# A change to a kernel

A Trainium2 kernel in Tile. Each change is traced through the code before it is run; then its result is given, and at the end why.

## The reference

~~~python
import numpy as np
def setup_inputs():
    batch, heads, seq, dim = 8, 8, 512, 64
    return {
        "q": np.random.randn(batch, heads, seq, dim).astype(np.float32),
        "k": np.random.randn(batch, heads, seq, dim).astype(np.float32),
    }
def reference(q: np.ndarray, k: np.ndarray) -> np.ndarray:
    scale = 1.0 / np.sqrt(q.shape[-1])
    return (np.einsum('bhqd,bhkd->bhqk', q, k) * scale).astype(np.float32)
import numpy as _np_drawn
_drawn = setup_inputs
def setup_inputs():
    _np_drawn.random.seed(56809997)
    return _drawn()
~~~

## The kernel

This version passes the check below.

~~~python
from contextlib import ExitStack
import concourse.bass as bass
import concourse.tile as tile
from concourse import bass_utils, mybir
from concourse._compat import with_exitstack
from concourse.masks import make_identity
@with_exitstack
def kernel_body(
    ctx: ExitStack,
    tc: tile.TileContext,
    q: bass.AP,
    k: bass.AP,
    out: bass.AP,
):
    nc = tc.nc
    B, H, S, D = q.shape
    scale = 1.0 / (D ** 0.5)
    P = 128
    UNITS = B // 2
    N = H
    M = P // (2 * H)
    R = S // M
    J = R // 2
    RO = 8
    U = S // RO
    JP = J // 2
    JJ = J // RO // 2
    W = 8
    IW = W // JJ
    TILES = N // 2
    f32 = mybir.dt.float32
    bf16 = mybir.dt.bfloat16
    q_r = q.rearrange("(v b) g (m j) d -> v (b g m) (j d)", b=2, j=R)
    k_r = k.rearrange("(v b) g (m j) d -> v (b g m) (j d)", b=2, j=R)
    out_r = out.rearrange("(v b) (t x h) (u i) k -> v (b t) (h u) x (i k)", b=2, x=2, h=2, i=RO)
    consts = ctx.enter_context(tc.tile_pool(name="consts", bufs=1))
    big_pool = ctx.enter_context(tc.tile_pool(name="big", bufs=3))
    bf_pool = ctx.enter_context(tc.tile_pool(name="bf", bufs=6))
    t_pool = ctx.enter_context(tc.tile_pool(name="t", bufs=2))
    tpsum_pool = ctx.enter_context(tc.tile_pool(name="tpsum", bufs=2, space=bass.MemoryType.PSUM))
    psum_pool = ctx.enter_context(tc.tile_pool(name="psum", bufs=2, space=bass.MemoryType.PSUM))
    pinned = tc.keep_in_program_order
    n_evac = 0
    n_tp = 0
    def evacuate(dst, src):
        nonlocal n_evac
        if n_evac % 2 == 0:
            pinned(nc.scalar.mul(out=dst, in_=src, mul=scale))
        else:
            pinned(nc.vector.tensor_scalar(out=dst, in0=src, scalar1=scale, scalar2=None,
                                           op0=mybir.AluOpType.mult))
        n_evac += 1
    def half(h):
        return slice(h * D, (h + 1) * D)
    def words(ap):
        return ap.bitcast(f32)
    def load_and_cast(v):
        xf = big_pool.tile([P, 2, 2, J * D], f32, name="big")
        both = []
        for x, src in enumerate((k_r, q_r)):
            nc.sync.dma_start(out=xf[:, x], in_=src[v].rearrange("p (s c) -> p s c", s=2))
        for x in range(2):
            xb = bf_pool.tile([P, JP, 2, D, 2], bf16, name="xb")
            wide = (1, RO)[x]
            for s in range(2):
                pinned(nc.gpsimd.tensor_copy(
                    out=xb[:, :, s].rearrange("p (g i) d e -> p g e i d", i=wide),
                    in_=xf[:, x, s].rearrange("p (g e i d) -> p g e i d", e=2, i=wide, d=D)))
            both.append(words(xb.rearrange("p j s d e -> p j (s d e)")))
        return both
    def rearrange(tp, pattern, dst):
        nonlocal n_tp
        copy = (nc.vector.tensor_copy, nc.scalar.copy)[n_tp % 2]
        n_tp += 1
        for s in range(2):
            src = tp[half(s)].rearrange(pattern, n=N, h=2)
            for h in range(2):
                pinned(copy(out=dst(s, h), in_=src[:, h]))
                yield
    def transpose(v, kb, qb):
        kT = t_pool.tile([P, N, M, 2, J], bf16, name="kT")
        qz = qzs[v % 2]
        ts[v] = (kT, qz)
        kw = words(kT)
        qw = words(qz)
        for j0 in range(0, JP, W):
            tp = tpsum_pool.tile([P, W, P], f32, name="tp")
            for j in range(W):
                pinned(nc.tensor.transpose(out=tp[:, j, :], identity=identity, in_=kb[:, j0 + j]))
            yield
            yield from rearrange(tp, "d j (n h m) -> d h n m j",
                                 lambda s, h: kw[half(h), :, :, s, j0:j0 + W])
        for i0 in range(0, RO, IW):
            tp = tpsum_pool.tile([P, IW, JJ, P], f32, name="tp")
            for i in range(IW):
                for jj in range(JJ):
                    pinned(nc.tensor.transpose(out=tp[:, i, jj, :], identity=identity,
                                               in_=qb[:, RO * jj + i0 + i]))
            yield
            yield from rearrange(tp, "d i jj (n h m) -> d h i n m jj",
                                 lambda s, h: qw[half(h), i0:i0 + IW, :, h * U // 2:(h + 1) * U // 2]
                                 .rearrange("d i n (m s jj) -> d s i n m jj", s=2, jj=JJ)[:, s])
    def scores(v, t):
        kT, qz = ts[v]
        o = big_pool.tile([P, 2, RO, S], f32, name="big")
        for x in range(2):
            n = 2 * t + x
            for i in range(0, RO, 2):
                ps = psum_pool.tile([P, 2, S], f32, name="ps")
                for w in range(2):
                    pinned(nc.tensor.matmul(out=ps[:, w, :], lhsT=qz[:, i + w, n, :],
                                            rhs=kT[:, n].rearrange("d m s j -> d (m s j)"),
                                            start=True, stop=True))
                evacuate(o[:, x, i:i + 2, :], ps)
                yield
        nc.sync.dma_start(out=out_r[v, t], in_=o.rearrange("p x i k -> p x (i k)"))
    def take(steps, count):
        for _ in range(count):
            next(steps, None)
    identity = consts.tile([P, P], dtype=f32)
    make_identity(nc, identity)
    qzs = [consts.tile([P, RO, N, P], bf16, name=f"qz{n}") for n in range(2)]
    for qz in qzs:
        nc.vector.memset(qz, 0.0)
    cast = [load_and_cast(v) for v in range(UNITS)]
    ts = {}
    for _ in transpose(0, *cast[0]):
        pass
    for v in range(UNITS):
        ahead = transpose(v + 1, *cast[v + 1]) if v + 1 < UNITS else iter(())
        for t in range(TILES):
            for n, _ in enumerate(scores(v, t)):
                take(ahead, 1 if v == 0 else int(n in (0, 2, 3, 5, 6)))
        for _ in ahead:
            pass
_INS = ['q', 'k']
_OUTS = [((8, 8, 512, 512), 'float32')]
def kernel(**inputs):
    import numpy as _np
    import concourse.bacc as _bacc
    import concourse.tile as _tile
    from concourse import mybir as _mybir
    from concourse.bass_utils import run_bass_kernel_spmd as _run
    nc = _bacc.Bacc("TRN2", target_bir_lowering=False, num_devices=1)
    arrays, args = {}, []
    for name in _INS:
        a = _np.ascontiguousarray(inputs[name])
        if a.dtype.kind in "iu":
            a = a.astype(_np.int64)
        arrays[f"in_{name}_dram"] = a
        args.append(nc.dram_tensor(f"in_{name}_dram", a.shape, _mybir.dt.from_np(a.dtype), kind="ExternalInput").ap())
    for i, (shape, dtype) in enumerate(_OUTS):
        dt = _mybir.dt.from_np(_np.dtype(dtype))
        args.append(nc.dram_tensor(f"out_{i}_dram", shape, dt, kind="ExternalOutput").ap())
    with _tile.TileContext(nc) as tc:
        kernel_body(tc, *args)
    r = _run(nc, [arrays], core_ids=[0])
    got = tuple(r.results[0][f"out_{i}_dram"] for i in range(len(_OUTS)))
    return got[0]
~~~

## The check

Each version is built for the chip and then run in the instruction-level simulator with its race detector on. The run must end, and the outputs must be finite and agree with the reference within bounds. A version can fail by a data race, a semaphore race, a deadlock, NaN or inf, wrong values, a read of memory that it has not written, or a refusal by the build. The simulator fills memory that was never written with NaN and refuses most reads of bytes that still belong to an earlier tile. Tile gives a tile its slot at its first write; tiles of one tag take their slots in the order in which the code first writes them, while other ready work may be reordered; a deadlock over slots is found when the kernel is built.

## Change 1, to the kernel above

~~~diff
--- before.py
+++ after.py
@@ -1,12 +1,7 @@
-from contextlib import ExitStack
 import concourse.bass as bass
 import concourse.tile as tile
 from concourse import bass_utils, mybir
-from concourse._compat import with_exitstack
-from concourse.masks import make_identity
-@with_exitstack
 def kernel_body(
-    ctx: ExitStack,
     tc: tile.TileContext,
     q: bass.AP,
     k: bass.AP,
@@ -28,111 +23,183 @@
     W = 8
     IW = W // JJ
     TILES = N // 2
+    CHUNKS = 4
+    SLOTS = 12
+    PAIRS = RO
     f32 = mybir.dt.float32
     bf16 = mybir.dt.bfloat16
+    mult = mybir.AluOpType.mult
+    names = ["ready", "room", "moved", "zeroed", "ident", "turn", "pe_act", "pe_dve",
+             "free0", "free1", "free2", "out_act", "out_dve", "staged"]
+    sem = {name: nc.alloc_semaphore(name) for name in names}
+    load_sems = [nc.alloc_semaphore(f"load{n}") for n in range(2 * UNITS)]
+    store_sems = [nc.alloc_semaphore(f"store{n}") for n in range(3)]
+    tc.close()
+    tc.compile()
     q_r = q.rearrange("(v b) g (m j) d -> v (b g m) (j d)", b=2, j=R)
     k_r = k.rearrange("(v b) g (m j) d -> v (b g m) (j d)", b=2, j=R)
-    out_r = out.rearrange("(v b) (t x h) (u i) k -> v (b t) (h u) x (i k)", b=2, x=2, h=2, i=RO)
-    consts = ctx.enter_context(tc.tile_pool(name="consts", bufs=1))
-    big_pool = ctx.enter_context(tc.tile_pool(name="big", bufs=3))
-    bf_pool = ctx.enter_context(tc.tile_pool(name="bf", bufs=6))
-    t_pool = ctx.enter_context(tc.tile_pool(name="t", bufs=2))
-    tpsum_pool = ctx.enter_context(tc.tile_pool(name="tpsum", bufs=2, space=bass.MemoryType.PSUM))
-    psum_pool = ctx.enter_context(tc.tile_pool(name="psum", bufs=2, space=bass.MemoryType.PSUM))
-    pinned = tc.keep_in_program_order
-    n_evac = 0
-    n_tp = 0
-    def evacuate(dst, src):
-        nonlocal n_evac
-        if n_evac % 2 == 0:
-            pinned(nc.scalar.mul(out=dst, in_=src, mul=scale))
-        else:
-            pinned(nc.vector.tensor_scalar(out=dst, in0=src, scalar1=scale, scalar2=None,
-                                           op0=mybir.AluOpType.mult))
-        n_evac += 1
+    out_r = out.rearrange("(v b) (t x h) (u i) k -> (v b t) (h u) x (i k)", b=2, x=2, h=2, i=RO)
+    bigs = [nc.alloc_sbuf_tensor(f"big{n}", [P, 2, RO, S], f32)[:] for n in range(3)]
+    xb = nc.alloc_sbuf_tensor("xb", [P, SLOTS * W, 2, D, 2], bf16)[:]
+    xs = nc.alloc_sbuf_tensor("xs", [P, W, 2, D, 2], bf16)[:]
+    kT = nc.alloc_sbuf_tensor("kT", [P, 2 * N, M, 2, J], bf16)[:]
+    qz = nc.alloc_sbuf_tensor("qz", [P, 2 * N, RO, P], bf16)[:]
+    identity = nc.alloc_sbuf_tensor("identity", [P, P], f32)[:]
+    tp = nc.alloc_psum_tensor("tp", [P, W, P], f32)[:]
+    pss = [nc.alloc_psum_tensor(f"ps{n}", [P, 2, S], f32)[:] for n in range(3)]
+    def words(ap):
+        return ap.bitcast(f32)
     def half(h):
         return slice(h * D, (h + 1) * D)
-    def words(ap):
-        return ap.bitcast(f32)
-    def load_and_cast(v):
-        xf = big_pool.tile([P, 2, 2, J * D], f32, name="big")
-        both = []
+    kw = words(kT)
+    qw = words(qz)
+    xw = words(xb.rearrange("p w s d e -> p w (s d e)"))
+    xsw = words(xs.rearrange("p w s d e -> p w (s d e)"))
+    keys = kT.rearrange("p n m s j -> p n (m s j)")
+    def xf(v):
+        return bigs[v % 3].rearrange("p x i k -> p (x i k)").rearrange(
+            "p (x s c) -> p x s c", x=2, s=2)
+    for v in range(UNITS):
+        if v == 3:
+            nc.sync.wait_ge(sem["staged"], 1)
         for x, src in enumerate((k_r, q_r)):
-            nc.sync.dma_start(out=xf[:, x], in_=src[v].rearrange("p (s c) -> p s c", s=2))
+            nc.sync.dma_start(out=xf(v)[:, x], in_=src[v].rearrange("p (s c) -> p s c", s=2)
+                              ).then_inc(load_sems[2 * v + x], 16)
+    def store_buffer(g):
+        return bigs[(g + 1) % 3]
+    for g in range(4 * UNITS):
+        nc.sync.wait_ge(sem["out_act"], g + 1)
+        nc.sync.wait_ge(sem["out_dve"], g + 1)
+        nc.sync.dma_start(out=out_r[g], in_=store_buffer(g).rearrange("p x i k -> p x (i k)")
+                          ).then_inc(store_sems[g % 3], 16)
+        if g >= 2 and g + 1 < 4 * UNITS:
+            nc.sync.wait_ge(store_sems[(g - 2) % 3], 16 * ((g - 2) // 3 + 1))
+            nc.sync.sem_inc(sem["room"], 1)
+    for n in range(3):
+        nc.sync.wait_ge(store_sems[n], 16 * len(range(n, 4 * UNITS, 3)))
+    nc.gpsimd.memset(identity, 0.0).then_inc(sem["ident"], 1)
+    nc.gpsimd.wait_ge(sem["ident"], 1)
+    nc.gpsimd.affine_select(out=identity, in_=identity, compare_op=mybir.AluOpType.not_equal,
+                            fill=1.0, base=0, pattern=[[-1, P]], channel_multiplier=1
+                            ).then_inc(sem["ident"], 1)
+    def fill(c):
+        if c > CHUNKS:
+            nc.gpsimd.wait_ge(sem["turn"], c)
+        w0 = c % SLOTS * W
+        nc.gpsimd.tensor_copy(out=xs.rearrange("p w s d e -> p (w s d e)"),
+                              in_=xb[:, w0:w0 + W].rearrange("p w s d e -> p (w s d e)")
+                              ).then_inc(sem["ready"], 1)
+    for v in range(UNITS):
         for x in range(2):
-            xb = bf_pool.tile([P, JP, 2, D, 2], bf16, name="xb")
-            wide = (1, RO)[x]
+            w0 = (v * CHUNKS + 2 * x) % SLOTS * W
+            nc.gpsimd.wait_ge(load_sems[2 * v + x], 16)
+            if v == 3:
+                nc.gpsimd.wait_ge(sem["turn"], CHUNKS)
             for s in range(2):
-                pinned(nc.gpsimd.tensor_copy(
-                    out=xb[:, :, s].rearrange("p (g i) d e -> p g e i d", i=wide),
-                    in_=xf[:, x, s].rearrange("p (g e i d) -> p g e i d", e=2, i=wide, d=D)))
-            both.append(words(xb.rearrange("p j s d e -> p j (s d e)")))
-        return both
-    def rearrange(tp, pattern, dst):
-        nonlocal n_tp
-        copy = (nc.vector.tensor_copy, nc.scalar.copy)[n_tp % 2]
-        n_tp += 1
-        for s in range(2):
-            src = tp[half(s)].rearrange(pattern, n=N, h=2)
-            for h in range(2):
-                pinned(copy(out=dst(s, h), in_=src[:, h]))
-                yield
-    def transpose(v, kb, qb):
-        kT = t_pool.tile([P, N, M, 2, J], bf16, name="kT")
-        qz = qzs[v % 2]
-        ts[v] = (kT, qz)
-        kw = words(kT)
-        qw = words(qz)
-        for j0 in range(0, JP, W):
-            tp = tpsum_pool.tile([P, W, P], f32, name="tp")
-            for j in range(W):
-                pinned(nc.tensor.transpose(out=tp[:, j, :], identity=identity, in_=kb[:, j0 + j]))
-            yield
-            yield from rearrange(tp, "d j (n h m) -> d h n m j",
-                                 lambda s, h: kw[half(h), :, :, s, j0:j0 + W])
-        for i0 in range(0, RO, IW):
-            tp = tpsum_pool.tile([P, IW, JJ, P], f32, name="tp")
-            for i in range(IW):
-                for jj in range(JJ):
-                    pinned(nc.tensor.transpose(out=tp[:, i, jj, :], identity=identity,
-                                               in_=qb[:, RO * jj + i0 + i]))
-            yield
-            yield from rearrange(tp, "d i jj (n h m) -> d h i n m jj",
-                                 lambda s, h: qw[half(h), i0:i0 + IW, :, h * U // 2:(h + 1) * U // 2]
-                                 .rearrange("d i n (m s jj) -> d s i n m jj", s=2, jj=JJ)[:, s])
-    def scores(v, t):
-        kT, qz = ts[v]
-        o = big_pool.tile([P, 2, RO, S], f32, name="big")
-        for x in range(2):
-            n = 2 * t + x
-            for i in range(0, RO, 2):
-                ps = psum_pool.tile([P, 2, S], f32, name="ps")
-                for w in range(2):
-                    pinned(nc.tensor.matmul(out=ps[:, w, :], lhsT=qz[:, i + w, n, :],
-                                            rhs=kT[:, n].rearrange("d m s j -> d (m s j)"),
-                                            start=True, stop=True))
-                evacuate(o[:, x, i:i + 2, :], ps)
-                yield
-        nc.sync.dma_start(out=out_r[v, t], in_=o.rearrange("p x i k -> p x (i k)"))
-    def take(steps, count):
-        for _ in range(count):
-            next(steps, None)
-    identity = consts.tile([P, P], dtype=f32)
-    make_identity(nc, identity)
-    qzs = [consts.tile([P, RO, N, P], bf16, name=f"qz{n}") for n in range(2)]
-    for qz in qzs:
-        nc.vector.memset(qz, 0.0)
-    cast = [load_and_cast(v) for v in range(UNITS)]
-    ts = {}
-    for _ in transpose(0, *cast[0]):
-        pass
-    for v in range(UNITS):
-        ahead = transpose(v + 1, *cast[v + 1]) if v + 1 < UNITS else iter(())
-        for t in range(TILES):
-            for n, _ in enumerate(scores(v, t)):
-                take(ahead, 1 if v == 0 else int(n in (0, 2, 3, 5, 6)))
-        for _ in ahead:
-            pass
+                src = xf(v)[:, x, s]
+                dst = xb[:, w0:w0 + JP, s]
+                if x == 0:
+                    src = src.rearrange("p (j e d) -> p j e d", e=2, d=D)
+                    dst = dst.rearrange("p j d e -> p j e d")
+                else:
+                    src = src.rearrange("p (j e i d) -> p j e i d", e=2, i=RO, d=D)
+                    dst = dst.rearrange("p (i j) d e -> p j e i d", i=RO)
+                cast = nc.gpsimd.tensor_copy(out=dst, in_=src)
+                if s == 1 and v == 0:
+                    cast.then_inc(sem["ready"], 2)
+        nc.gpsimd.drain().then_inc(sem["staged" if v == 0 else "room"], 1)
+        if v in (1, 2):
+            fill(CHUNKS + v - 1)
+    for c in range(CHUNKS + 2, CHUNKS * UNITS):
+        fill(c)
+    pe = nc.tensor
+    def turn(src, dst):
+        for w in range(W):
+            ins = pe.transpose(out=dst[:, w], identity=identity, in_=src[:, w])
+        ins.then_inc(sem["turn"], 1)
+    def take(name, count=1):
+        pe.wait_ge(sem[name], count).then_inc(sem[name], -count)
+    def scores(n2, p):
+        x, i = p // 4, p % 4 * 2
+        take(f"free{p % 3}")
+        ps = pss[p % 3]
+        for w in range(2):
+            ins = pe.matmul(out=ps[:, w, :],
+                            lhsT=qz[:, bass.ds(n2 + x, 1), i + w].rearrange("p n c -> p (n c)"),
+                            rhs=keys[:, bass.ds(n2 + x, 1)].rearrange("p n c -> p (n c)"),
+                            start=True, stop=True)
+        ins.then_inc(sem["pe_dve" if p % 2 else "pe_act"], 1)
+    pe.addr_align(bass.FETCH_BLOCK_INSTRUCTIONS, max_nops=0)
+    pe.wait_ge(sem["ident"], 2)
+    first = [tp] + [ps.rearrange("p w (c k) -> p (w c) k", k=P) for ps in pss]
+    for c in range(CHUNKS):
+        take("ready")
+        turn(xw[:, c * W:(c + 1) * W], first[c])
+    take("moved", 3 * CHUNKS)
+    for n in range(3):
+        pe.sem_inc(sem[f"free{n}"], 1)
+    with pe.Fori(0, CHUNKS * (UNITS - 1)) as g:
+        take("moved", CHUNKS)
+        take("room")
+        n2 = g % (2 * TILES) * 2
+        for p in range(3):
+            scores(n2, p)
+        take("ready")
+        turn(xsw, tp)
+        for p in range(3, PAIRS):
+            scores(n2, p)
+    take("moved", CHUNKS)
+    with pe.Fori(CHUNKS * (UNITS - 1), CHUNKS * UNITS) as g:
+        take("room")
+        n2 = g % (2 * TILES) * 2
+        for p in range(PAIRS):
+            scores(n2, p)
+    def move(copy, c, s, tile_):
+        v, t = divmod(c, CHUNKS)
+        n0 = v % 2 * N
+        h0 = t % 2 * W
+        if t < 2:
+            src = tile_[half(s)].rearrange("d j (n h m) -> d h n m j", n=N, h=2)
+        else:
+            src = tile_[half(s)].rearrange("d (i jj) (n h m) -> d h i n m jj", jj=JJ, n=N, h=2)
+            h0 = t % 2 * IW
+        for h in range(2):
+            if t < 2:
+                dst = kw[half(h), n0:n0 + N, :, s, h0:h0 + W]
+            else:
+                dst = qw[half(h), n0:n0 + N, h0:h0 + IW, h * U // 2:(h + 1) * U // 2].rearrange(
+                    "d n i (m s jj) -> d s i n m jj", s=2, jj=JJ)[:, s]
+            copy(out=dst, in_=src[:, h]).then_inc(sem["moved"], 1)
+    def evacuator(engine, copy, scaled, parity, done, drained):
+        engine.addr_align(bass.FETCH_BLOCK_INSTRUCTIONS // 2, max_nops=0)
+        if parity:
+            for v in range(2):
+                engine.memset(qz[:, v * N:(v + 1) * N], 0.0).then_inc(sem["zeroed"], 1)
+        for c in range(CHUNKS):
+            engine.wait_ge(sem["turn"], c + 1)
+            if c == 2 and not parity:
+                engine.wait_ge(sem["zeroed"], 2)
+            move(copy, c, parity, first[c])
+        count = 0
+        for g in range(CHUNKS * UNITS):
+            o = store_buffer(g)
+            for p in range(parity, PAIRS, 2):
+                x, i = p // 4, p % 4 * 2
+                count += 1
+                engine.wait_ge(done, count)
+                scaled(o[:, x, i:i + 2, :], pss[p % 3]).then_inc(sem[f"free{p % 3}"], 1)
+                c = g + CHUNKS
+                if p in (1, 2) and c < CHUNKS * UNITS:
+                    engine.wait_ge(sem["turn"], c + 1)
+                    move(copy, c, parity, tp)
+            engine.drain().then_inc(drained, 1)
+    evacuator(nc.scalar, nc.scalar.copy,
+              lambda o, ps: nc.scalar.mul(out=o, in_=ps, mul=scale),
+              0, sem["pe_act"], sem["out_act"])
+    evacuator(nc.vector, nc.vector.tensor_copy,
+              lambda o, ps: nc.vector.tensor_scalar(out=o, in0=ps, scalar1=scale, scalar2=None,
+                                                    op0=mult),
+              1, sem["pe_dve"], sem["out_dve"])
 _INS = ['q', 'k']
 _OUTS = [((8, 8, 512, 512), 'float32')]
 def kernel(**inputs):
~~~

### Trace

1. The hunks in order.
 - The Tile pools, `pinned` and `make_identity` go. `tc.close(); tc.compile()` is followed by raw instructions, with 14 named semaphores, 8 load and 3 store semaphores.
 - Fixed buffers appear: `bigs` ×3, `xb`, `xs`, `kT`, `qz`, `identity`; PSUM `tp` and `pss` ×3.
 - The sync queue gets loads, stores and `room`. GpSimd gets the identity, casts and `fill`. PE gets prologue turns and two `Fori` loops. ACT and DVE get `evacuator`.

2. Space. SBUF per partition: bigs 3·32768 = 98304, xb 96·512 = 49152, xs 4096, kT 16384, qz 32768, identity 512; the sum is 201216 of about 212992 bytes. PSUM: tp 4096 plus 3·4096 = 16384 bytes, exactly 8 banks, two per tensor. Both fit, provided the closed Tile context keeps nothing, and no pool was opened in it.

3. Layout. With J=32, JP=16, JJ=2 and W=8, the k cast writes word row j, as before. The q cast writes `"p (i j) d e -> p j e i d"`, so row is 2i+jj. Chunk 2 holds i 0..3 and chunk 3 holds i 4..7, and `move` unpacks `"d (i jj) (n h m)"` with `h0 = t % 2 * IW`. That matches. `kT` slot n0+n and `n2 = g % 8 * 2` give v%2·8+2t for g=4v+t; g=5 gives 10, which is unit 1, t=1. `o[:, x, i:i+2]` with x=p//4, i=p%4·2 covers all 16 rows. Values agree with the old arithmetic.

4. Does `fill` read the right bytes after they are written? v=1 casts to rows 32..63, drains, then `fill(4)` copies rows 32..39. v=2 writes rows 64..95; `fill(5)` takes 40..47. v=3 wraps to rows 0..31 after `wait_ge(sem["turn"], CHUNKS)`, when PE has finished chunks 0..3; `fill(12)` reads rows 0..7. Each cast is followed by `nc.gpsimd.drain()` before any `fill` of that unit. Reuse of `xs`: `fill(c)` for c>4 waits `turn >= c`, so chunk c-1 has been read.

5. Are the first `ready` increments early? Only the s=1 cast carries `then_inc(sem["ready"], 2)`; the s=0 cast precedes it. The Trainium skill's GPSIMD page says each core handles its own 16 partitions and completion needs all eight cores' writes drained. Each core, in FIFO order, does s=0 before s=1, so the s=1 completion covers both casts. Counts: 2+2 for four prologue takes, then fills 4..15 for 12 loop takes.

6. `moved`. Each engine makes two copies per chunk, so a chunk gives 4; the prologue gives 16. PE does `take("moved", 3 * CHUNKS)`, 12, then the first trip takes 4. Which increments meet the 12? ACT may have given 8 and DVE 4, or 6 and 6, since the four turns do not wait on moves. What follows the 12 is only `pe.sem_inc(sem[f"free{n}"], 1)`; no matmul starts until the second take, after which all 16 have landed. Data is safe. Strictly, though, the wait at 12 can be met by varying increments, which leaves a suspicion under the semaphore check. In later trips exactly 4 are outstanding: chunk g+4 moves in trip g and the next turn comes after the take in trip g+1. Total 64 = 12 + 48 + 4.

7. `room`. GpSimd gives 3 (v=1,2,3), sync gives 13 (g=2..14), and PE takes 12+4. Can a sync increment stand in for a GpSimd one? Sync's first waits `out_act >= 3`, which needs group 2's matmuls, behind the third take, which only GpSimd could supply. No. Buffers: group 0 uses big1 after v=1's cast, group 1 uses big2, group 2 uses big0 after v=3's cast. Group 3 uses big1 after `store_sems[0] >= 16`. At g=14 the increment frees group 15; g=15 adds none.

8. Loads and stores. The v=3 load into big0 waits `staged`, raised by the drain after v=0's casts. Every load has its own semaphore. Store g+3 on the same semaphore cannot be issued before store g has landed, because of `room`. The final waits are 96, 80, 80 for 6, 5, 5 stores.

9. PSUM reuse. `free0` covers p=0 (ACT), 3 (DVE), 6 (ACT), one credit at a time; `free1` covers 1, 4, 7; `free2` covers 2, 5. The credit carries to the next g. Prologue chunks 1..3 sit in `pss` and are moved before the first score. `tp` is rewritten only after the take of `moved`. ACT reads partitions 0..63 and DVE 64..127 of tp's banks, which are different quadrants; the PSUM page allows that. Score evacuations that the two engines can have in flight together use different tensors.

10. Operand overwrite. Chunk g+4 moves into the other half of `kT` and `qz`, last read by unit v-1. The move waits a `turn` increment issued after those matmuls, and the TensorE page has matmuls complete in program order. Last prefetch: g=11 moves chunk 15, then `take("moved", CHUNKS)` precedes the tail loop.

11. Zeros. DVE memsets all of `qz` in two halves; ACT waits `zeroed >= 2` at c=2. DVE's own c=2 move overwrites zeros with no own wait. This is a write after a write on one strict FIFO queue, with moves 0 and 1 between, not the read-after-write that the VectorE page warns of. The GpSimd identity read-after-write has `wait_ge(sem["ident"], 1)`, and PE waits 2.

12. Deadlock in a trip? PE issues p=0..2, then needs `ready`; `fill(c)` needs `turn >= c`, already reached. DVE moves after p=1 and ACT after p=2, both waiting that turn, which needs nothing more from them. PE's p=3 needs ACT's p=0. At g=2 PE waits for v=3's cast, which follows `fill(5)`, needing only chunk 4's turn from g=0. It runs through. `drain().then_inc` closes `out_act` and `out_dve`.

13. Builder surface. Negative `then_inc(sem[name], -count)`, `pe.Fori`, `addr_align` and `tc.close()` inside the context are not described in lines that decide their legality. Each operand itself is legal: GpSimd touches no PSUM, matmul N is 512, outputs are fp32.

14. Weighing. No data fault or cycle was found. The riskiest new access is the matmul reading `kT`/`qz` behind the split `moved` count, closed by the loop's `take("moved", CHUNKS)`. The 12-of-16 wait leaves some chance of a semaphore race report, and the unseen builder calls some chance of a refusal. The forecast is a pass.

Verdict before the run: it passes the check (chance of passing: 68 in 100).

### Result

The version failed with a data race.

~~~text
RaceCondition: Single-core race (core 0)
WRITE(qz) without proper synchronization with prior op WRITE(qz) which is DVE instruction #1, but this WRITE is only synchronized with DVE instructions through #0.
Prior Instruction I-767 : DVE Memset out=[dt.uint32@qz_set:[[8192, 128], [1, 4096]]] mode=Const constant=0  update:S[zeroed]++1
Current Instruction I-776 : DVE TensorCopy wait:S[turn]>=3 out=[dt.float32@qz_set+2:[[8192, 64], [64, 4], [512, 8], [4, 8], [1, 2]]] in=[dt.float32@ps1_set+65536:[[1024, 64], [256, 4], [16, 8], [1, 8], [128, 2]]]  update:S[moved]++1
~~~

## Why change 1 failed

Another version passed the same check. Against the failing version:

~~~diff
--- before.py
+++ after.py
@@ -135,7 +135,7 @@
     for c in range(CHUNKS):
         take("ready")
         turn(xw[:, c * W:(c + 1) * W], first[c])
-    take("moved", 3 * CHUNKS)
+    pe.wait_ge(sem["moved"], 4 * CHUNKS).then_inc(sem["moved"], -3 * CHUNKS)
     for n in range(3):
         pe.sem_inc(sem[f"free{n}"], 1)
     with pe.Fori(0, CHUNKS * (UNITS - 1)) as g:
@@ -177,7 +177,7 @@
                 engine.memset(qz[:, v * N:(v + 1) * N], 0.0).then_inc(sem["zeroed"], 1)
         for c in range(CHUNKS):
             engine.wait_ge(sem["turn"], c + 1)
-            if c == 2 and not parity:
+            if c == 2:
                 engine.wait_ge(sem["zeroed"], 2)
             move(copy, c, parity, first[c])
         count = 0
~~~

The message names the pair. I-767, a `DVE Memset` of 4096 uint32 words per partition starting at `qz_set`, is `engine.memset(qz[:, v * N:(v + 1) * N], 0.0)` at v=0. I-776, a DVE TensorCopy with `wait:S[turn]>=3` reading `ps1_set+65536` (partition 64 of `first[2]`), is DVE's first `move` at c=2 (s=1, h=0), writing into those zeroed words.

The memset increments `zeroed`, but DVE skips the wait because of `if c == 2 and not parity`; only ACT waits. `turn >= 3` brings no ordering either, since PE has waited only on `ident` and `ready` by then.

The message gives the rule: DVE's write must be synchronized with DVE instruction #1, and it is synchronized only through #0. Queue order does not count. The second hunk, `if c == 2:`, makes DVE wait for `zeroed >= 2`, a real ordering that cures the race.

Chip harm is unclear, not run. The VectorE page denies that the DRAIN makes a same-engine read-after-write safe, yet says one intervening DVE op removes that staleness. Here the second memset and four copies intervene, so harm looks unlikely. In the Tile kernel at the top, Tile generated the semaphores around `nc.vector.memset(qz, 0.0)`.

The trace in hindsight. Step 11 found the exact place, "DVE's own c=2 move overwrites zeros with no own wait", then closed it with "a write after a write on one strict FIFO queue". That took issue order for completion order and dismissed the VectorE page's warning because it speaks of reads. The printed guard `and not parity`, the `then_inc(sem["zeroed"], 1)` that DVE never waits on, and PE's waits before turn 2 together show that no semaphore links the two writes. Step 14's "No data fault or cycle was found" falls with it.

Step 6's suspicion about `take("moved", 3 * CHUNKS)` is justified. Its counts are right: 16 increments, and no matmul until all have landed. Where all increments are equal, as the +1s here, an increment that a wait did not count is safe only when it is ordered after the wait or after the increments that the wait counted. Nothing orders ACT's and DVE's prologue copies so, and the wait at 12 is a semaphore race, though the run reported the `qz` race instead. The passing version does not have it: that wait now needs `4 * CHUNKS`, i.e. 16, and subtracts 12.

To carry over. When a Tile kernel is rewritten with hand-placed semaphores, check every pair of overlapping writes on one of ACT, DVE and GpSimd, such as a memset and a later copy on DVE, for a semaphore wait or an explicit drain that reaches the earlier write. Being on the same FIFO queue did not satisfy the race detector here.
